# A change to a kernel

A Trainium2 kernel in Tile. Each change is traced through the code before it is run; then its result is given, and at the end why.

## The inputs

From the reference program:

~~~python
D_MODEL = 1024
BATCH = 1
SEQ = 1024
DEPTH = 1
D_MIX = 2 * D_MODEL
ATTN_WIDTH = D_MIX // 2
SB_HEAD_DIM = 64
SB_HEADS = ATTN_WIDTH // SB_HEAD_DIM
SB_BLOCK = 128
SSD_WIDTH = D_MIX - ATTN_WIDTH
SSD_HEAD_DIM = 64
SSD_HEADS = SSD_WIDTH // SSD_HEAD_DIM
SSD_GROUPS = 2
SSD_STATE = 128
SSD_CONV_K = 4
SSD_CHUNK = 128
SSD_CONV_CH = SSD_WIDTH + 2 * SSD_GROUPS * SSD_STATE
IN_SPLITS = (ATTN_WIDTH, ATTN_WIDTH, ATTN_WIDTH, SSD_WIDTH, SSD_WIDTH,
             SSD_GROUPS * SSD_STATE, SSD_GROUPS * SSD_STATE, SSD_HEADS)
D_IN = sum(IN_SPLITS)
MEM_LEN = 256
XA_HEADS = 4
XA_HEAD_DIM = D_MODEL // XA_HEADS
D_FF = 2816
EPS = 1e-6
kernel_name = "hybrid_sb_ssd_macaron_layer"
_drawn_inputs = setup_inputs
def setup_inputs(seed: int = 0) -> dict:
    key = jax.random.key(seed)
    ks = iter(jax.random.split(key, 40))
    def w(shape, fan_in):
        return jax.random.normal(next(ks), (DEPTH,) + shape, jnp.float32) * fan_in ** -0.5
    def gain(n):
        return 1.0 + 0.02 * jax.random.normal(next(ks), (DEPTH, n), jnp.float32)
    x = jax.random.normal(next(ks), (BATCH, SEQ, D_MODEL), jnp.float32)
    mem = jax.random.normal(next(ks), (BATCH, MEM_LEN, D_MODEL), jnp.float32)
    dt0 = jnp.exp(jax.random.uniform(next(ks), (DEPTH, SSD_HEADS), jnp.float32,
                                     math.log(1e-3), math.log(1e-1)))
    dt_bias = dt0 + jnp.log(-jnp.expm1(-dt0))
    a_log = jnp.log(jax.random.uniform(next(ks), (DEPTH, SSD_HEADS), jnp.float32, 1.0, 16.0))
    return {
        "x": x, "mem": mem,
        "ffn1_pre_g": gain(D_MODEL),
        "ffn1_w_gu": w((D_MODEL, 2 * D_FF), D_MODEL),
        "ffn1_w_down": w((D_FF, D_MODEL), D_FF),
        "ffn1_post_g": gain(D_MODEL),
        "mix_pre_g": gain(D_MODEL),
        "w_in": w((D_MODEL, D_IN), D_MODEL),
        "conv_w": w((SSD_CONV_K, SSD_CONV_CH), SSD_CONV_K),
        "conv_b": 0.02 * jax.random.normal(next(ks), (DEPTH, SSD_CONV_CH), jnp.float32),
        "dt_bias": dt_bias,
        "a_log": a_log,
        "d_skip": 1.0 + 0.1 * jax.random.normal(next(ks), (DEPTH, SSD_HEADS), jnp.float32),
        "ssd_norm_g": gain(SSD_WIDTH),
        "attn_norm_g": gain(ATTN_WIDTH),
        "w_out": w((D_MIX, D_MODEL), D_MIX),
        "mix_post_g": gain(D_MODEL),
        "xa_pre_g": gain(D_MODEL),
        "mem_g": gain(D_MODEL),
        "xa_wq": w((D_MODEL, D_MODEL), D_MODEL),
        "xa_wkv": w((D_MODEL, 2 * D_MODEL), D_MODEL),
        "xa_wo": w((D_MODEL, D_MODEL), D_MODEL),
        "xa_post_g": gain(D_MODEL),
        "ffn2_pre_g": gain(D_MODEL),
        "ffn2_w_gu": w((D_MODEL, 2 * D_FF), D_MODEL),
        "ffn2_w_down": w((D_FF, D_MODEL), D_FF),
        "ffn2_post_g": gain(D_MODEL),
    }
def setup_inputs(seed=0):
    import zlib
    import numpy as np
    out = dict(_drawn_inputs(seed))
    spreads = {}
    factors = {'ffn1_pre_g': 3.666,
     'ffn1_post_g': 5.249,
     'mix_pre_g': 3.197,
     'conv_b': 3.94,
     'ssd_norm_g': 5.686,
     'attn_norm_g': 5.826,
     'mix_post_g': 4.117,
     'xa_pre_g': 4.922,
     'mem_g': 3.336,
     'xa_post_g': 17.598,
     'ffn2_pre_g': 30.755,
     'ffn2_post_g': 45.034,
     'd_skip': 8.0}
    for name, (base, spread) in spreads.items():
        noise = np.random.default_rng([zlib.crc32(name.encode()), seed]).standard_normal(out[name].shape)
        drawn = base * np.exp(spread * noise) if base else spread * noise
        out[name] = __import__('jax').numpy.asarray(drawn.astype(out[name].dtype))
    for name, factor in factors.items():
        out[name] = (out[name] * factor).astype(out[name].dtype)
    return out
~~~

## The kernel

This version passes the check below. Parts that the changes do not touch are left out, as marked.

~~~python
from contextlib import ExitStack, contextmanager
import numpy as np
import concourse.bacc as bacc
import concourse.bass as bass
import concourse.tile as tile
from concourse import mybir
from concourse.bass_utils import run_bass_kernel_spmd
F32 = mybir.dt.float32
F32R = mybir.dt.float32r
BF16 = mybir.dt.bfloat16
AF = mybir.ActivationFunctionType
ALU = mybir.AluOpType
AX = mybir.AxisListType
PSUM = bass.MemoryType.PSUM
P = 128
S = 1024
H = 512
KT = 8
D_MODEL = 1024
NFF = 22
MEM = 256
EPS = 1e-6
BIG = 131072.0
PARAMS = [
# ... lines 25 to 31 stand in the diff
for _n, _w in PARAMS:
    PCOL[_n] = (_c, _w)
    _c += _w
NPAR = _c
CONST_N = 128 * 5
NOSYNC = mybir.DependencyInfo(mybir.DependencyClass.NoSync, mybir.DependencyReason.DATA)
class Kern:
    def __init__(self, nc, tc, ap):
        self.nc, self.tc, self.ap = nc, tc, ap
        self.uid = 0
        self.clock = 0.0
# ... lines 43 to 47 left out
    def nm(self, base):
        self.uid += 1
        return f"{base}_{self.uid}"
    def t(self, pool, shape, dt, tag, bufs=None):
        kw = {} if bufs is None else {"bufs": bufs}
        return pool.tile(shape, dt, tag=tag, name=self.nm(tag), **kw)
    @contextmanager
    def pools(self, tag, left, right):
        with ExitStack() as st:
            def pool(n, **kw):
                return st.enter_context(
                    self.tc.tile_pool(name=self.nm(tag + n), bufs=1, reuse_waits="tile", **kw)
                )
            yield [pool(n) for n in left] + [pool(n, side="right") for n in right] + [pool("ps", space=PSUM)]
    def par(self, name, i=0, n=1):
        c, _ = PCOL[name]
        return self.params[:, c + i : c + i + n]
    def _after(self, ins, prev):
        self.tc.add_manual_dep(ins, prev.name, NOSYNC, reason="order on TensorE")
    def _pe(self, inst, cost):
        ins = inst.ins
        if self.floating is not None:
            if self.floating:
                self._after(ins, self.floating[-1])
            self.floating.append(ins)
# ... lines 73 to 91 left out
    def mm(self, out, lhsT, rhs, start, stop):
        n = 1
        for d in out.shape[1:]:
            n *= d
        dt = rhs.dtype
        cost = n * 0.422 * (4 if dt == F32 else 1)
        if dt == F32R and n < 256:
            cost = 213.0
        self._pe(self.nc.tensor.matmul(out, lhsT, rhs, start=start, stop=stop), cost)
    def tr(self, out, src, ident=None):
        self._pe(self.nc.tensor.transpose(out, src, self.ident if ident is None else ident), 109.0)
    @contextmanager
    def pinned(self, at):
        self.floating = []
        yield
        if self.floating:
            self.pins.append((at, self.floating[0]))
        self.floating = None
    @staticmethod
    def run_all(gen):
        for _ in gen:
            pass
    def merge(self, a, ta, b, tb):
        ca = cb = 0.0
        live = [True, True]
        while live[0] or live[1]:
            i = 0 if live[0] and (not live[1] or ca * tb <= cb * ta) else 1
            t0 = self.clock
            try:
                next((a, b)[i])
            except StopIteration:
                live[i] = False
            d = self.clock - t0
            if i == 0:
                ca += d
            else:
                cb += d
    def wtile(self, src, gain):
# ... lines 130 to 132 left out
        if gain is not None:
            nc.gpsimd.tensor_tensor(
                out=raw, in0=raw, in1=gain.unsqueeze(2).to_broadcast([P, KT, P]), op=ALU.mult
            )
        hi = self.t(self.wp, [P, KT, P], F32R, "whi", bufs=3)
        lo = self.t(self.wp, [P, KT, P], F32R, "wlo", bufs=3)
        self.split(hi, lo, raw)
        return hi, lo
    def wstream(self, srcs, ahead=1):
        q = []
        srcs = list(srcs)
        while srcs or q:
            while srcs and len(q) <= ahead:
                q.append(self.wtile(*srcs.pop(0)))
            yield q.pop(0)
    def split(self, hi, lo, src, eng=None):
        self.kp(self.nc.scalar.copy(hi, src))
        self.kp(
            (eng or self.nc.vector).tensor_tensor(out=lo, in0=src, in1=hi.bitcast(F32), op=ALU.subtract)
        )
    def mm3(self, ps, pairs, first=True, last=True):
        n = len(pairs)
        for i, (wh, wl, xh, xl) in enumerate(pairs):
            self.mm(ps, wh, xh, first and i == 0, False)
            self.mm(ps, wh, xl, False, False)
            self.mm(ps, wl, xh, False, last and i == n - 1)
    def proj(self, w, hh):
        wh, wl = w
        ps = self.t(self.mmp, [P, H], F32, "mm")
# ... lines 162 to 167 left out
    def kvproj(self, w, mh, ml):
        wh, wl = w
        ps = self.t(self.mmp, [P, H], F32, "mm")[:, 0:MEM]
# ... lines 171 to 178 left out
    def proj_now(self, w, hh):
        g = self.proj(w, hh)
        while True:
            try:
                next(g)
            except StopIteration as e:
                return e.value
    def rms_cols(self, groups, c, ones=None, r2=None):
        nc = self.nc
        ps = self.t(self.msp, [P, H], F32, "ms", bufs=1)
        nb = 0
        for accs in groups:
            for b in range(accs[0].shape[1] // P):
                for i, acc in enumerate(accs):
                    self.mm(
# ... lines 194 to 217 left out
        ps = self.t(pool, [P, H], F32, tag, bufs=1)
# ... lines 219 to 239 left out
    def post(self, hh, gname, r2, out=None, step=None, cs=slice(0, H)):
# ... lines 241 to 248 left out
        def cols():
# ... lines 250 to 308 left out
    def rows_of(self, c, tag, pool, bufs=1):
# ... lines 310 to 319 left out
    def down(self, blocks, halves, first, cs=slice(0, H)):
# ... lines 321 to 344 left out
    def ffn(self, wgu, wdn, gpre, gpost, out=None, begin=None):
        nc = self.nc
        with self.pools("ff", ["a"], ["f"]) as (sp, fp, dnp):
            self.fp, self.dp, self.db, self.dnp = fp, fp, 4, dnp
            self.new_F()
            g = self.par(gpre, 0, 8)
            NB = NFF // 2
            def gate(ps, hh):
                t = self.t(sp, [P, H], F32, "ft", bufs=2)
                nc.vector.tensor_tensor(out=t, in0=ps, in1=self.R[hh], op=ALU.mult)
                nc.scalar.activation(t, t, AF.Silu)
                return t
            def up(t, ps):
                nc.vector.tensor_tensor(out=t, in0=t, in1=ps, op=ALU.mult)
                hi = self.t(sp, [P, H], F32R, "hhi", bufs=7)
                lo = self.t(sp, [P, H], F32R, "hlo", bufs=7)
                self.split(hi, lo, t, nc.gpsimd)
                return hi, lo
            def one(f, hh, act):
                t = gate(self.proj_now(next(W), hh), hh)
                act[(f, hh)] = up(t, self.proj_now(next(W), hh))
            def both(f, act):
                w = next(W)
                ts = [gate(self.proj_now(w, hh), hh) for hh in range(2)]
                w = next(W)
# ... lines 370 to 385 left out
            else:
                w = [self.wtile(*W[0])]
                begin(0)
                w.append(self.wtile(*W[1]))
                begin(1)
                w.append(self.wtile(*W[2]))
                ts = []
                for hh in range(2):
                    t = gate(self.proj_now(w[0], hh), hh)
                    act[(0, hh)] = up(t, self.proj_now(w[1], hh))
                    ts.append(gate(self.proj_now(w[2], hh), hh))
                W = self.wstream(W[3:])
                w = next(W)
# ... lines 399 to 425 left out
            else:
                for c in range(2):
                    cs = slice(c * 256, c * 256 + 256)
                    self.down(last, [1], False, cs)
                    self.run_later(float("inf"))
                    self.post(1, gpost, self.C[1], out, cs=cs, step=None if c else 600)
    def ssd(self):
        nc, ap = self.nc, self.ap
        g = self.par("mix_pre_g", 0, 8)
        with self.pools("ss", ["a"], ["b"]) as (ep, sp, pp):
            def evac(ps, u, hh):
                nc.vector.tensor_tensor(out=u[:, hh * H : (hh + 1) * H], in0=ps, in1=self.R[hh], op=ALU.mult)
            def conv(u, ti, out):
                nc.scalar.activation(
                    out, u, AF.Identity, scale=self.par("conv_w", 4 * ti + 3), bias=self.par("conv_b", ti)
                )
                for k in range(3):
                    o = out[:, 3 - k : S]
                    nc.vector.scalar_tensor_tensor(
                        out=o, in0=u[:, 0 : S - 3 + k], scalar=self.par("conv_w", 4 * ti + k), in1=o,
                        op0=ALU.mult, op1=ALU.add,
# ... lines 447 to 450 left out
            def conv_tile(w, ti, tag, bufs):
                u = self.t(ep, [P, S], F32, "u", bufs=2)
                for hh in range(2):
                    evac((yield from self.proj(w, hh)), u, hh)
# ... lines 455 to 457 left out
            def z_tile(w):
                out = self.t(ep, [P, S], F32, "zs", bufs=3)
                for hh in range(2):
                    evac((yield from self.proj(w, hh)), out, hh)
                return out
            def dt_weights():
                raw = self.t(ep, [P, KT, 16], F32, "dtraw")
                nc.sync.dma_start(out=raw, in_=ap["w_dt"])
                nc.gpsimd.tensor_tensor(
                    out=raw, in0=raw, in1=g.unsqueeze(2).to_broadcast([P, KT, 16]), op=ALU.mult
                )
                w2 = self.t(ep, [P, KT, 32], F32R, "dtw")
                self.split(w2[:, :, 0:16], w2[:, :, 16:32], raw)
                return w2
            def dt_half(w2, dtT, hh):
                ps = self.t(self.mmp, [32, H], F32, "mm")
                for k in range(KT):
                    self.mm(ps, w2[:, k, :], self.XH[hh][k], k == 0, False)
                    self.mm(ps, w2[:, k, :], self.XL[hh][k], False, k == KT - 1)
                nc.vector.tensor_tensor(
                    out=dtT[:, hh * H : (hh + 1) * H], in0=ps, in1=self.R[hh][0:32, :], op=ALU.mult
                )
            def dt_cols(dtT):
                pt = self.t(self.msp, [P, 8, 32], F32, "ms", bufs=1)
                for c in range(8):
                    self.tr(pt[:, c, :], dtT[:, c * P : (c + 1) * P], self.ident[0:32, 0:32])
                sb = self.t(ep, [P, 8, 32], F32, "dtw")
# ... lines 485 to 487 left out
                ln, adt = tmp[1][:, 0], tmp[1][:, 1]
                nc.vector.tensor_tensor(out=x, in0=sb[:, :, 0:16], in1=sb[:, :, 16:32], op=ALU.add)
                nc.vector.tensor_tensor(
                    out=x, in0=x,
                    in1=self.par("dt_bias", 0, 16).unsqueeze(1).to_broadcast([P, 8, 16]), op=ALU.add,
                )
                nc.scalar.activation(ex, x, AF.Abs)
                nc.scalar.activation(ex, ex, AF.Exp, scale=-1.0)
                nc.vector.tensor_scalar(out=u, in0=ex, scalar1=1.0, scalar2=None, op0=ALU.add)
                nc.scalar.activation(ln, u, AF.Ln)
                nc.vector.tensor_scalar(out=u, in0=u, scalar1=-1.0, scalar2=None, op0=ALU.add)
                nc.vector.tensor_scalar(out=m, in0=u, scalar1=0.0, scalar2=None, op0=ALU.is_equal)
                nc.vector.tensor_tensor(out=ln, in0=ln, in1=m, op=ALU.add)
                nc.vector.tensor_tensor(out=u, in0=u, in1=m, op=ALU.add)
                nc.vector.reciprocal(u, u)
                nc.vector.tensor_tensor(out=ln, in0=ln, in1=u, op=ALU.mult)
                nc.vector.tensor_tensor(out=ln, in0=ln, in1=ex, op=ALU.mult)
                dt = self.t(sp, [P, 8, 16], F32, "dt")
                nc.vector.scalar_tensor_tensor(
                    out=dt, in0=x, scalar=0.0, in1=ln, op0=ALU.max, op1=ALU.add
                )
                a = self.t(sp, [P, 16], F32, "dta")
                nc.scalar.activation(a, self.par("a_log", 0, 16), AF.Exp)
                nc.vector.scalar_tensor_tensor(
# ... lines 512 to 521 stand in the diff
                for c in range(8):
                    cs = slice(c * P, (c + 1) * P)
                    ps = self.t(pp, [P, 2, P], F32, "seg", bufs=2)
                    self.mm(ps[:, 0, :], Bt[:, cs], Ct[:, cs], True, True)
# ... lines 526 to 552 stand in the diff
                    self.tr(xp[:, i * P : (i + 1) * P], xs[i][:, cs])
                xdt = self.t(sp, [P, 4, 64], F32, "xdt", bufs=2)
                nc.vector.tensor_tensor(
                    out=xdt, in0=xp[:, :].rearrange("p (h d) -> p h d", h=4),
# ... lines 557 to 578 stand in the diff
                Sn = None
                if c < 7:
                    sps = self.t(pp, [P, 4, 64], F32, "st", bufs=1)
                    self.mm(sps, Bl[:, c, :], xdec, True, True)
                    Sn = self.t(sp, [P, 4, 64], F32, "S", bufs=2)
                    if St is None:
# ... lines 585 to 591 stand in the diff
                    o = yp[(h % 2) * 64 : (h % 2) * 64 + 64, h // 2, :]
                    self.mm(o, xdt[:, h, :], M[:, h, :], True, St is None)
                    if St is not None:
                        self.mm(o, St[:, h, :], CE[:, h, :], False, True)
                for i in range(2):
                    nc.vector.scalar_tensor_tensor(
                        out=xs[i][:, cs], in0=xs[i][:, cs], scalar=self.par("d_skip", 2 * qd + i),
                        in1=yp[:, i, :], op0=ALU.mult, op1=ALU.add,
                    )
                return Sn
# ... lines 602 to 609 stand in the diff
                    for n, (qd, c) in enumerate(order):
                        cur, nxt = nxt, None
                        if n < 15:
                            nxt = early(*order[n + 1])
                            yield
                        St = chunk(qd, c, None if c == 0 else St, *cur)
                        if c == 7:
                            ready.append(qd)
                        gates()
                        yield
            ready, yacc = [], []
            def gates():
                while ready and ("z", ready[0]) in env:
                    qd = ready.pop(0)
                    if qd % 2 == 0:
                        if qd == 2:
                            group_norm(0)
                        yacc[:] = [self.t(sp, [P, H], F32, f"yacc{hh}") for hh in range(2)]
                    gate(qd)
            def gate(qd):
                xs, zs = env["x", qd], env["z", qd]
                silu(zs)
                for hh in range(2):
                    hsl = slice(hh * H, (hh + 1) * H)
                    for i in range(2):
                        o = zs[i][:, hsl]
                        nc.gpsimd.tensor_tensor(out=o, in0=o, in1=xs[i][:, hsl], op=ALU.mult)
                        nc.sync.dma_start(out=self.mix_d[8 + 2 * qd + i][:, hsl], in_=o)
                        if qd % 2 == 0 and i == 0:
                            nc.scalar.square(yacc[hh], o)
                        else:
                            sq = self.t(self.tp, [P, H], F32, f"sq{i}")
                            nc.scalar.square(sq, o)
                            nc.vector.tensor_tensor(out=yacc[hh], in0=yacc[hh], in1=sq, op=ALU.add)
            def group_norm(gr):
                c = self.norm_c[gr] = self.t(self.rp, [P, 8], F32, f"cy{gr}")
                self.rms_cols([[y] for y in yacc], c, ones=self.ones512)
            def mem_prep():
                mh = [self.t(sp, [P, 4, MEM], F32R, "xs", bufs=4) for _ in range(2)]
                ml = [self.t(ep, [P, 4, MEM], F32R, "u", bufs=2) for _ in range(2)]
                keep = self.t(sp, [P, S], F32, "Ct", bufs=2)
                acc, rm = keep[:, 0:MEM], keep[:, MEM : 2 * MEM]
                for q in range(2):
                    raw = self.t(self.wp, [P, 4, MEM], F32, "wraw", bufs=2)
                    nc.sync.dma_start(out=raw, in_=ap["memT"][:, 4 * q : 4 * q + 4, :])
                    for i in range(4):
                        if q == 0 and i == 0:
                            nc.scalar.square(acc, raw[:, 0, :])
                        else:
                            sq = self.t(self.tp, [P, H], F32, f"sq{i % 2}")[:, 0:MEM]
                            nc.scalar.square(sq, raw[:, i, :])
                            nc.gpsimd.tensor_tensor(out=acc, in0=acc, in1=sq, op=ALU.add)
                    self.split(mh[q], ml[q], raw)
                return mh, ml, acc, rm
            def keys(n0, n1):
                mh, ml, acc, rm = env["mem"]
# ... lines 666 to 669 left out
                for n in range(n0, n1):
                    ps = yield from self.kvproj(next(W), mh, ml)
# ... lines 672 to 674 left out
                    nc.vector.tensor_tensor(out=t, in0=ps, in1=rm, op=ALU.mult)
                    i = n % 2
                    if i == 0:
                        env["ko"] = self.t(sp, [P, 4, MEM], F32R, "Bt")
                    o = env["ko"]
                    self.split(o[:, i, :], o[:, 2 + i, :], t)
                    if i == 1:
                        for j in range(2):
                            nc.gpsimd.dma_start(out=self.kv_d[n // 2][j], in_=o[:, 2 * j : 2 * j + 2, :])
            env = {}
            gm = self.par("mem_g", 0, 8)
# ... lines 686 to 691 stand in the diff
                ):
                    out = []
                    if kind == "z":
                        for i in range(2):
                            out.append((yield from z_tile(next(W))))
                    elif kind == "x":
                        for i in range(2):
                            out.append((yield from conv_tile(next(W), 2 * n + i, "xs", 4)))
                        silu(out)
                    else:
                        out.append((yield from conv_tile(next(W), 9, "Bt", 1)))
                        out.append((yield from conv_tile(next(W), 11, "Ct", 2)))
                        silu(out)
                    env[kind, n] = out
                    if (kind, n) == ("z", 2):
                        env["mem"] = mem_prep()
                yield from keys(0, 5)
            us = [self.t(ep, [P, S], F32, "u", bufs=2) for _ in range(2)]
            us.append(self.t(sp, [P, S], F32, "Ct", bufs=2))
            us.append(self.t(sp, [P, S], F32, "xs", bufs=4))
            outs = [
                self.t(sp, [P, S], F32, tag, bufs=n) for tag, n in (("Bt", 1), ("Ct", 2), ("xs", 4), ("xs", 4))
            ]
            dtT = self.t(ep, [P, S], F32, "zs", bufs=3)[0:32, :]
            dtw = dt_weights()
            for i in range(4):
                evac(self.proj_now(next(W), 0), us[i], 0)
            dt_half(dtw, dtT, 0)
            for i, ti in enumerate((8, 10, 0, 1)):
# ... lines 721 to 728 stand in the diff
                    env["dt"] = dt_cols(dtT)
# ... lines 730 to 737 stand in the diff
            group_norm(1)
    def attention(self):
        nc, ap = self.nc, self.ap
        g = self.par("mix_pre_g", 0, 8)
        with self.pools("at", ["a"], []) as (sp, pp):
            turn = [0]
            def tr_tile(shape):
                turn[0] ^= 1
                if turn[0]:
                    return self.t(pp, shape, F32, "tr", bufs=1)
                return self.t(self.msp, shape, F32, "ms", bufs=1)
            oacc = self.t(sp, [64, S], F32, "oacc")
            gm = self.par("mem_g", 0, 8)
# ... lines 751 to 754 left out
            def inproj(p):
                QS = [self.t(sp, [P, S], F32R, "qs", bufs=3) for _ in range(2)]
                KH = [self.t(sp, [P, S], F32R, "kh", bufs=3) for _ in range(2)]
                KL = [self.t(sp, [P, S], F32R, "kl", bufs=3) for _ in range(2)]
                V = [self.t(sp, [P, 8, P], F32R, "v", bufs=3) for _ in range(2)]
                heads[p] = (QS, KH, KL, V)
                def evac(ps, hh):
                    t = self.t(sp, [P, H], F32, "ev", bufs=2)
                    nc.vector.tensor_tensor(out=t, in0=ps, in1=self.R[hh], op=ALU.mult)
                    return t
                def vtr(hh, t):
# ... lines 766 to 769 left out
                    for a in range(2):
                        self.split(
                            V[a][:, 4 * hh : 4 * hh + 4, 0:64], V[a][:, 4 * hh : 4 * hh + 4, 64:128], src[:, a]
                        )
                def qevac(t, sl):
                    for a in range(2):
                        src = t[a * 64 : a * 64 + 64, :]
                        dh, dl = QS[a][0:64, sl], QS[a][64:128, sl]
                        nc.scalar.copy(dh, src)
                        nc.vector.tensor_tensor(out=dl, in0=src, in1=dh.bitcast(F32), op=ALU.subtract)
                def kevac(t, sl):
                    for a in range(2):
                        src = t[a * 64 : a * 64 + 64, :]
                        nc.scalar.copy(KH[a][0:64, sl], src)
                        nc.scalar.copy(KH[a][64:128, sl], src)
# ... lines 785 to 788 left out
                h0, h1 = slice(0, H), slice(H, S)
                wq = next(W)
                qevac(evac((yield from self.proj(wq, 0)), 0), h0)
                qevac(evac((yield from self.proj(wq, 1)), 1), h1)
                wk = next(W)
                kevac(evac((yield from self.proj(wk, 0)), 0), h0)
                wv = next(W)
                tv = []
                for hh in range(2):
                    tv.append(evac((yield from self.proj(wv, hh)), hh))
                last = self.proj(wk, 1)
                for n in range(6):
                    next(last)
# ... lines 802 to 805 left out
                kevac(evac((yield from last), 1), h1)
            def scores(p, a, c):
                QS, KH, KL = (x[a] for x in heads[p][:3])
                A = []
                for i in (2 * c, 2 * c + 1):
# ... lines 811 to 815 left out
                    for s0, s1 in ((0, w0), (w0, Wd)):
# ... lines 817 to 819 left out
                        z = self.t(pp, [P, H], F32, "z", bufs=2)
                        last = s1 == Wd
                        self.mm(z[:, 0:n], q, KH[:, s0:s1], True, False)
                        self.mm(z[:, 0:n], q, KL[:, s0:s1], False, not last)
                        if last:
                            self.mm(z[:, n - P : n], self.identb, self.maskb, False, True)
                        nc.scalar.activation(nb[:, s0:s1], z[:, 0:n], AF.Sigmoid, scale=-0.125)
                        nc.scalar.activation(be[:, s0:s1], z[:, 0:n], AF.Sigmoid, scale=0.125)
                    nc.gpsimd.memset(nb[:, Wd : Wd + 1], 1.0)
                    nc.vector.tensor_tensor_scan(
                        out=nb[:, 0:Wd][:, ::-1], data0=nb[:, 0:Wd][:, ::-1], data1=nb[:, 0:Wd][:, ::-1],
                        initial=1.0, op0=ALU.mult, op1=ALU.bypass,
                    )
                    (nc.gpsimd if i % 2 == 0 else nc.vector).tensor_tensor(
                        out=be[:, 0:Wd], in0=be[:, 0:Wd], in1=nb[:, 1 : Wd + 1], op=ALU.mult
                    )
                    A.append(be)
                    yield
                return A
            def finish(p, a, c, av):
                tl = self.t(self.tp, [P, H], F32, "sq0")[0:64, 0:256]
                o = self.t(sp, [64, 256], F32, "o", bufs=2)
                nc.scalar.copy(tl, av[64:128, :])
                nc.vector.tensor_tensor(out=o, in0=av[0:64, :], in1=tl, op=ALU.add)
                csl = slice(c * 256, (c + 1) * 256)
# ... lines 845 to 847 left out
                else:
                    nc.scalar.square(tl, o)
                    nc.gpsimd.tensor_tensor(out=oacc[:, csl], in0=oacc[:, csl], in1=tl, op=ALU.add)
            box = {}
            def transpose(p, a, c, A, jj):
# ... lines 853 to 856 left out
                first = 1 if edge else 0
# ... lines 858 to 860 left out
                for n in range(first, 4):
                    b = 2 * jj + 1 - n // 2
                    self.tr(tr[:, n, :], A[n % 2][:, b * P : (b + 1) * P])
                self.split(ath[:, first:4, :], atl[:, first:4, :], tr[:, first:4, :])
                def prod():
                    V = heads[p][3][a]
                    if jj == 0:
                        box["av"] = self.t(pp, [P, 256], F32, "av", bufs=1)
                    av = box["av"]
                    for j in range(2):
                        x = slice(2 - 2 * j, 4 - 2 * j)
                        for src in (ath, atl):
                            self.mm(
# ... lines 874 to 885 left out
            def values(p, a, c, A):
                for jj in range(c + 1):
                    prods.append((p, transpose(p, a, c, A, jj)))
                    yield
                    yield from drain(2)
            def units(p):
                for a in range(2):
                    for c in range(4):
                        A = yield from scores(p, a, c)
                        if pend:
                            yield from values(*pend.pop())
                        pend.append((p, a, c, A))
            def mem_prep():
                m = [self.t(sp, [P, 4, MEM], F32R, tag, bufs=3) for tag in ("qs", "kh", "kl", "v")]
                for q in range(2):
                    for i in range(2):
                        raw = self.t(sp, [P, 2, MEM], F32, "ev", bufs=2)
                        nc.sync.dma_start(out=raw, in_=ap["memT"][:, 4 * q + 2 * i : 4 * q + 2 * i + 2, :])
                        self.split(m[q][:, 2 * i : 2 * i + 2, :], m[2 + q][:, 2 * i : 2 * i + 2, :], raw)
# ... lines 905 to 928 left out
            def tail():
                yield from units(7)
                yield from values(*pend.pop())
                yield from drain(0)
# ... lines 933 to 941 left out
    def mix_out(self):
        nc, ap = self.nc, self.ap
        with self.pools("mo", ["a"], ["f"]) as (sp, fp, dnp):
# ... lines 945 to 951 left out
            def load(kt, hh):
                raw = self.t(sp, [P, H], F32, "oraw", bufs=2)
                nc.sync.dma_start(out=raw, in_=self.mix_d[kt][:, hh * H : (hh + 1) * H])
                hi = self.t(sp, [P, H], F32R, "ohi", bufs=11)
# ... lines 956 to 973 left out
            for n, (hh, part) in enumerate(passes):
# ... lines 975 to 977 left out
                for d0 in range(0, 8, 2):
                    ws = [next(W), next(W)]
                    ps = {}
                    for kk in range(2):
                        for j in range(2):
# ... lines 983 to 993 left out
                            if part and kk == 0:
                                nc.vector.tensor_tensor(out=F, in0=ps[j], in1=R[0], op=ALU.mult)
                            else:
                                t = self.t(self.tp, [P, H], F32, "sq0")
                                nc.vector.tensor_tensor(out=t, in0=ps[j], in1=R[1 if part else 2], op=ALU.mult)
                                nc.gpsimd.tensor_tensor(out=F, in0=F, in1=t, op=ALU.add)
# ... lines 1000 to 1010 left out
    def xattn(self):
        nc, ap = self.nc, self.ap
        g = self.par("xa_pre_g", 0, 8)
        with self.pools("xf", ["a", "b"], ["f"]) as (sp, sp2, fp, pp):
            self.fp = fp
# ... lines 1016 to 1024 left out
            def qproj(s):
                hh = s // 4
                q[s] = []
                for i in range(2):
                    ps = yield from self.proj(next(W), hh)
                    hi = self.t(sp, [P, H], F32R, "qh", bufs=4)
                    lo = self.t(sp, [P, H], F32R, "ql", bufs=4)
                    t = self.t(self.tp, [P, H], F32, f"sq{i}")
                    nc.vector.tensor_tensor(out=t, in0=ps, in1=self.R[hh], op=ALU.mult)
                    self.split(hi, lo, t, nc.gpsimd)
                    q[s].append((hi, lo))
            def scores(s):
                KH, KL = K[s]
                p[s] = []
                for tb in range(4):
                    ts_ = slice(tb * P, (tb + 1) * P)
                    ps = self.t(pp, [P, 512], F32, "dn", bufs=3)[:, 0:MEM]
# ... lines 1042 to 1044 left out
                    nc.vector.reduce_max(out=mx, in_=ps, axis=AX.X)
                    nc.vector.tensor_scalar(out=mx, in0=mx, scalar1=-0.0625, scalar2=None, op0=ALU.mult)
                    e = self.t(sp, [P, MEM], F32, "p", bufs=4)
                    nc.scalar.activation(e, ps, AF.Exp, bias=mx, scale=0.0625, accum_out=sm)
                    nc.vector.reciprocal(sm, sm)
                    nc.vector.tensor_scalar(out=e, in0=e, scalar1=sm, scalar2=None, op0=ALU.mult)
                    p[s].append(e)
                    yield
            def values(s):
                VH, VL = V[s]
                pT = [[self.t(sp, [P, H], F32R, f"pt{n}{m}", bufs=1) for m in range(2)] for n in range(2)]
                for tp in range(2):
                    tr = self.t(pp, [P, 2, 256], F32, "tr", bufs=1)
# ... lines 1058 to 1060 left out
                    c = slice(tp * 256, tp * 256 + 256)
                    for m in range(2):
                        self.split(pT[0][m][:, c], pT[1][m][:, c], tr[:, m, :])
                    yield
                for i in range(2):
                    ps = self.t(pp, [P, H], F32, "dn", bufs=3)
                    c = slice(i * P, (i + 1) * P)
                    self.mm3(ps, [(VH[:, m, c], VL[:, m, c], pT[0][m], pT[1][m]) for m in range(2)])
                    hi = self.t(sp if s % 4 < 2 else sp2, [P, H], F32R, "oh", bufs=4)
                    lo = self.t(sp if s % 4 < 2 else sp2, [P, H], F32R, "ol", bufs=4)
                    self.split(hi, lo, ps)
                    o[s // 4].append((hi, lo))
                    yield
            def zip_(*gens):
                gens = list(gens)
                while gens:
                    for x in list(gens):
                        try:
                            next(x)
# ... lines 1080 to 1086 left out
            def out_copy(ps, hh):
                F = self.t(fp, [P, H], F32, f"F{len(self.F[hh])}")
                nc.scalar.copy(F, ps)
                self.F[hh].append(F)
# ... lines 1091 to 1094 left out
            self.merge(scores(0), 2600, qproj(1), 8300)
            for s in range(8):
# ... lines 1097 to 1099 left out
                if s == 4:
                    self.F[0] = []
                    for d in range(8):
                        ps = self.t(self.mmp, [P, H], F32, "mm")
                        self.run_all(out_part(ps, next(W), 0, 0, 8))
# ... lines 1105 to 1111 left out
                if s < 7:
                    step = zip_(values(s), scores(s + 1))
                    if s < 6:
                        self.merge(step, 6100, qproj(s + 2), 8300)
# ... lines 1116 to 1119 left out
            ws = [next(W), next(W)]
            ps = [self.t(self.mmp, [P, H], F32, "mm") for _ in range(2)]
            v = values(7)
            next(v)
            next(v)
# ... lines 1125 to 1127 left out
            for d in range(8):
# ... lines 1129 to 1131 left out
                else:
                    x = self.t(self.mmp, [P, H], F32, "mm")
                    self.run_all(out_part(x, next(W), 1, 0, 8))
# ... lines 1135 to 1137 left out
    def run(self):
        nc, tc, ap = self.nc, self.tc, self.ap
        with tc.tile_pool(name="const", bufs=1) as cp, tc.tile_pool(name="state", bufs=1, reuse_waits="tile") as xp, \
                tc.tile_pool(name="rp", bufs=1) as rp, tc.tile_pool(name="tp", bufs=1) as tp, \
                tc.tile_pool(name="wp", bufs=1, reuse_waits="tile") as wp, \
                tc.tile_pool(name="mmp", bufs=3, space=PSUM) as mmp, \
                tc.tile_pool(name="msp", bufs=1, space=PSUM) as msp:
            self.rp, self.tp, self.mmp, self.msp = rp, tp, mmp, msp
            self.params = self.t(cp, [P, NPAR], F32, "params")
            nc.sync.dma_start(out=self.params, in_=ap["params"])
            self.XH = [[self.t(xp, [P, H], F32R, f"xh{hh}{d}") for d in range(KT)] for hh in range(2)]
            self.xp, self.wp = xp, wp
            self.XL = [[self.xl(hh, F32R) for d in range(KT)] for hh in range(2)]
            self.R, self.C = [None, None], [None, None]
            self.ident = self.t(cp, [P, P], F32, "ident")
            self.tri = self.t(cp, [P, P], F32, "tri")
            self.ones = self.t(cp, [P, 1], F32, "ones")
            self.ones512 = self.t(cp, [P, 1], F32, "ones512")
            self.sutri = self.t(cp, [P, P], F32R, "sutri")
            self.onesr = self.t(cp, [P, P], F32R, "onesr")
            self.identb = self.t(cp, [P, P], BF16, "identb")
            self.maskb = self.t(cp, [P, P], BF16, "maskb")
            self.eps = self.t(cp, [P, 1], F32, "eps")
            nc.gpsimd.memset(self.eps, EPS)
            nc.gpsimd.memset(self.ones, 1.0 / D_MODEL)
            nc.gpsimd.memset(self.ones512, 1.0 / 512.0)
            self.one = self.onesr.bitcast(F32)
            nc.gpsimd.memset(self.one, 1.0)
            def consts():
                cst = self.t(self.fp, [P, 4, P], F32, "rpost")
                nc.sync.dma_start(out=cst, in_=ap["consts"])
                nc.scalar.copy(self.ident, cst[:, 0, :])
                nc.scalar.copy(self.tri, cst[:, 1, :])
                nc.scalar.copy(self.sutri, cst[:, 2, :])
                nc.scalar.copy(self.identb, cst[:, 0, :])
                nc.scalar.copy(self.maskb, cst[:, 3, :])
                for n in ("ffn1_post_g", "ffn2_post_g"):
                    g = self.par(n, 0, 8)
                    nc.vector.tensor_scalar(out=g, in0=g, scalar1=0.5, scalar2=None, op0=ALU.mult)
            def load_x(hh):
                accs = self.new_accs()
                for d in range(KT):
                    x = self.F[hh][d]
                    nc.sync.dma_start(out=x, in_=ap["xT"][d, :, hh * H : (hh + 1) * H])
                    self.split(self.XH[hh][d], self.XL[hh][d], x)
                    self.sumsq(accs, d, x)
                return accs
            def begin(step):
                if step == 0:
# ... lines 1187 to 1193 left out
            ]
            self.norm_c = {}
            self.mix_d = [tc.dram_tile([P, S], F32, name=f"mix{i}") for i in range(16)]
            self.ffn(ap["w_gu1"], ap["w_dn1"], "ffn1_pre_g", "ffn1_post_g", begin=begin)
            self.ssd()
            self.attention()
            self.mix_out()
            self.xattn()
            self.ffn(ap["w_gu2"], ap["w_dn2"], "ffn2_pre_g", "ffn2_post_g", ap["out"])
def _consts():
    i = np.arange(P)
    ident = (i[:, None] == i[None, :]).astype(np.float32)
    tri = (i[:, None] <= i[None, :]).astype(np.float32)
# ... lines 1207 to 1212 stand in the diff
    return np.ascontiguousarray(np.stack([r[:, :, c : c + P].transpose(1, 0, 2) for c in cols]))
def _dtiles(w):
    k = w.shape[0]
    return np.ascontiguousarray(w.reshape(k // 256, 2, P, 4, 256).transpose(0, 3, 2, 1, 4))
def _cols(v):
    return v.reshape(-1, P).T
def _layout(inp):
    a = {n: np.asarray(v) for n, v in inp.items()}
    x = a["x"][0].T.reshape(KT, P, S)
# ... lines 1222 to 1232 stand in the diff
            par.append(_cols(v))
    gu_cols = [o + f * P for f in range(NFF) for o in (0, NFF * P)]
    qkv = [o + p * P for p in range(8) for o in (0, 1024, 2048)]
    zc, xc, bc, cc = 3072, 4096, 5120, 5376
    ssd = 2 * [bc, cc, xc, xc + P]
    for c, n in ((xc, 1), (zc, 0), (bc, 0), (xc, 2), (zc, 1), (xc, 3), (zc, 2), (zc, 3)):
        ssd += [bc + P, cc + P] if c == bc else [c + (2 * n + i) * P for i in range(2)]
    w_in = a["w_in"][0]
    return {
        "xT": np.ascontiguousarray(x),
        "memT": np.ascontiguousarray(m),
        "params": np.ascontiguousarray(np.concatenate(par, axis=1)),
# ... lines 1245 to 1248 left out
        "w_dt": np.ascontiguousarray(w_in[:, 5632:].reshape(KT, P, 16).transpose(1, 0, 2)),
        "w_qkv": _tiles(w_in, qkv),
        "w_out": np.concatenate([_tiles(a["w_out"][0][i : i + 1024], [d * P for d in range(8)]) for i in (0, 1024)]),
# ... lines 1252 to 1267 left out
def kernel(**inputs):
# ... lines 1269 to 1271 left out
    out = np.asarray(r.results[0]["out_h"]).reshape(D_MODEL, S)
    return np.ascontiguousarray(out.T).reshape(1, S, D_MODEL)
~~~

## The check

Each version is built for the chip and then run in the instruction-level simulator with its race detector on. The run must end, and the outputs must be finite and agree with the reference within bounds. A version can fail by a data race, a semaphore race, a deadlock, NaN or inf, wrong values, a read of memory that it has not written, or a refusal by the build. The simulator fills memory that was never written with NaN and refuses most reads of bytes that still belong to an earlier tile. Tile gives a tile its slot at its first write; tiles of one tag take their slots in the order in which the code first writes them, while other ready work may be reordered; a deadlock over slots is found when the kernel is built.

## Change 1, to the kernel above

~~~diff
--- before.py
+++ after.py
@@ -25,7 +25,7 @@
     ("ffn1_pre_g", 8), ("ffn1_post_g", 8), ("mix_pre_g", 8), ("mix_post_g", 8),
     ("xa_pre_g", 8), ("mem_g", 8), ("xa_post_g", 8), ("ffn2_pre_g", 8), ("ffn2_post_g", 8),
     ("attn_norm_g", 8), ("ssd_norm_g", 8), ("conv_w", 48), ("conv_b", 12), ("d_skip", 8),
-    ("dt_bias", 16), ("a_log", 16),
+    ("dt_bias", 16), ("a_log", 16), ("sel", 10),
 ]
 PCOL = {}
 _c = 0
@@ -512,10 +512,29 @@
                     out=adt, in0=dt, scalar=-1.0, in1=a[:, :].unsqueeze(1).to_broadcast([P, 8, 16]),
                     op0=ALU.mult, op1=ALU.mult,
                 )
-                ah = self.t(sp, [P, 8, 16], F32R, "adth")
-                al = self.t(sp, [P, 8, 16], F32R, "adtl")
-                self.split(ah, al, adt)
-                return dt, ah, al
+                wide = self.t(ep, [P, 8, 4, 8, 4], F32, "zs", bufs=3)
+                nc.gpsimd.memset(wide, 0.0)
+                for n in range(4):
+                    nc.vector.tensor_copy(wide[:, :, :, n, :], adt.rearrange("p c (q h) -> p c q h", q=4))
+                wide = wide.rearrange("p c q n h -> p c (q n h)")
+                hi = self.t(ep, [P, 8, P], F32R, "zs", bufs=3)
+                row = self.t(sp, [P, 8, P], F32R, "csr")
+                col = self.t(sp, [P, 8, P], F32R, "csc")
+                for b in range(2):
+                    ps = self.t(self.msp, [P, 4, P], F32, "ms", bufs=1)
+                    for c in range(4):
+                        self.mm(ps[:, c, :], wide[:, 4 * b + c, :], self.tri, True, True)
+                    self.split(hi[:, 4 * b : 4 * b + 4, :], row[:, 4 * b : 4 * b + 4, :], ps)
+                for i, o in ((3, col), (0, row)):
+                    nc.vector.tensor_scalar(
+                        out=o, in0=row.bitcast(F32), scalar1=self.par("sel", i + 1), scalar2=self.par("sel", i + 2),
+                        op0=ALU.mult, op1=ALU.add,
+                    )
+                    nc.vector.scalar_tensor_tensor(
+                        out=o, in0=hi.bitcast(F32), scalar=self.par("sel", i), in1=o.bitcast(F32),
+                        op0=ALU.mult, op1=ALU.add,
+                    )
+                return dt, row, col
             def bc(Bt, Ct):
                 cbm = self.t(sp, [P, 8, P], F32, "cbm")
                 Bl = self.t(sp, [P, 8, P], F32, "Bl")
@@ -526,27 +545,29 @@
                     self.tr(ps[:, 1, :], Bt[:, cs])
                     nc.vector.tensor_tensor(out=cbm[:, c, :], in0=ps[:, 0, :], in1=self.tri, op=ALU.mult)
                     nc.scalar.copy(Bl[:, c, :], ps[:, 1, :])
+                    yield
                 return Ct, cbm, Bl
-            tri4 = self.tri[:, :].unsqueeze(1).to_broadcast([P, 4, P])
             def early(qd, c):
                 hs = slice(4 * qd, 4 * qd + 4)
-                xs, (Ct, cbm, Bl), (dt, ah, al) = env["x", qd], env["g", qd // 2], env["dt"]
-                rh = self.t(sp, [P, 4, P], F32R, "rh", bufs=2)
-                rl = self.t(sp, [P, 4, P], F32R, "rl", bufs=2)
-                for r, a in ((rh, ah), (rl, al)):
-                    nc.gpsimd.tensor_tensor(
-                        out=r, in0=tri4,
-                        in1=a[:, c, hs].bitcast(F32).unsqueeze(2).to_broadcast([P, 4, P]), op=ALU.mult,
-                    )
+                xs, (Ct, cbm, Bl), (dt, row, col) = env["x", qd], env["g", qd // 2], env["dt"]
+                rs = slice(32 * qd, 32 * qd + 16)
+                rb = self.t(sp, [P, 4, P], F32R, "rb", bufs=2)
+                nc.gpsimd.tensor_tensor(
+                    out=rb[rs], in0=row[rs, c, :].bitcast(F32).unsqueeze(1).to_broadcast([16, 4, P]),
+                    in1=self.par("sel", 6, 4)[rs].unsqueeze(2).to_broadcast([16, 4, P]), op=ALU.mult,
+                )
                 seg = self.t(pp, [P, 4, P], F32, "seg", bufs=2)
-                es = self.t(pp, [P, 4, P], F32, "seg", bufs=2)
-                for ps, w in ((seg, self.sutri), (es, self.onesr)):
-                    self.mm(ps, w, rh, True, False)
-                    self.mm(ps, w, rl, False, True)
+                self.mm(seg, col[rs, c, :], rb[rs], True, True)
                 L = self.t(sp, [P, 4, P], F32, "L", bufs=2)
-                E = self.t(sp, [P, 4, P], F32, "E", bufs=2)
                 nc.scalar.activation(L, seg, AF.Exp)
-                nc.scalar.activation(E, es, AF.Exp)
+                E = ed = None
+                if c > 0:
+                    es = self.t(pp, [P, 4, P], F32, "seg", bufs=2)
+                    self.mm(es, self.onesr[32 * qd : 32 * qd + 8, :], rb[32 * qd : 32 * qd + 8], True, True)
+                    E = self.t(sp, [P, 4, P], F32, "E", bufs=2)
+                    ed = self.t(sp, [P, 4, 1], F32, "ed", bufs=2)
+                    nc.scalar.activation(E, es, AF.Exp)
+                    nc.scalar.activation(ed, es[:, :, P - 1 : P], AF.Exp)
                 cs = slice(c * P, (c + 1) * P)
                 xp = self.t(self.msp, [P, 256], F32, "ms", bufs=1)
                 for i in range(2):
@@ -557,22 +578,22 @@
                     in1=dt[:, c, hs].unsqueeze(2).to_broadcast([P, 4, 64]), op=ALU.mult,
                 )
                 M = self.t(sp, [P, 4, P], F32, "M", bufs=2)
-                nc.vector.tensor_tensor(
-                    out=M, in0=L, in1=cbm[:, c, :].unsqueeze(1).to_broadcast([P, 4, P]), op=ALU.mult
+                nc.vector.scalar_tensor_tensor(
+                    out=M, in0=L, scalar=1.0, in1=cbm[:, c, :].unsqueeze(1).to_broadcast([P, 4, P]),
+                    op0=ALU.min, op1=ALU.mult,
                 )
-                CE = xdec = None
+                xdec = None
                 if c > 0:
-                    CE = self.t(sp, [P, 4, P], F32, "CE", bufs=2)
                     nc.vector.tensor_tensor(
-                        out=CE, in0=E, in1=Ct[:, cs].unsqueeze(1).to_broadcast([P, 4, P]), op=ALU.mult
+                        out=E, in0=E, in1=Ct[:, cs].unsqueeze(1).to_broadcast([P, 4, P]), op=ALU.mult
                     )
                 if c < 7:
                     xdec = self.t(sp, [P, 4, 64], F32, "xdec", bufs=2)
                     nc.gpsimd.tensor_tensor(
                         out=xdec, in0=xdt, in1=L[:, :, P - 1 : P].to_broadcast([P, 4, 64]), op=ALU.mult
                     )
-                return E, xdt, M, CE, xdec
-            def chunk(qd, c, St, E, xdt, M, CE, xdec):
+                return ed, xdt, M, E, xdec
+            def chunk(qd, c, St, ed, xdt, M, CE, xdec):
                 xs, Bl = env["x", qd], env["g", qd // 2][2]
                 cs = slice(c * P, (c + 1) * P)
                 yp = self.t(pp, [P, 2, P], F32, "y", bufs=1)
@@ -585,7 +606,7 @@
                         nc.vector.tensor_copy(Sn, sps)
                     else:
                         nc.gpsimd.tensor_tensor(
-                            out=Sn, in0=St, in1=E[:, :, P - 1 : P].to_broadcast([P, 4, 64]), op=ALU.mult
+                            out=Sn, in0=St, in1=ed.to_broadcast([P, 4, 64]), op=ALU.mult
                         )
                         nc.vector.tensor_tensor(out=Sn, in0=Sn, in1=sps, op=ALU.add)
                 for h in range(4):
@@ -602,8 +623,7 @@
             def chunks():
                 for gr in range(2):
                     if gr:
-                        env["g", gr] = bc(*env["bc", gr])
-                        yield
+                        env["g", gr] = yield from bc(*env["bc", gr])
                     order = [(2 * gr + n // 8, n % 8) for n in range(16)]
                     nxt = early(*order[0])
                     yield
@@ -686,6 +706,10 @@
             W = self.wstream(
                 [(ap["w_ssd"][i], g) for i in range(24)] + [(ap["w_kv"][i], gm) for i in range(8)]
             )
+            def fill_some(gen, n):
+                for _ in range(n):
+                    next(gen)
+                    yield
             def inproj():
                 for kind, n in (
                     ("x", 1), ("z", 0), ("bc", 1), ("x", 2), ("z", 1), ("x", 3), ("z", 2), ("z", 3)
@@ -721,8 +745,6 @@
                 evac(self.proj_now(next(W), 1), us[i], 1)
                 if i == 0:
                     dt_half(dtw, dtT, 1)
-                if i == 3:
-                    env["g", 0] = bc(*outs[0:2])
                 conv(us[i], ti, outs[i])
                 if i == 1:
                     silu(outs[0:2])
@@ -730,8 +752,9 @@
             silu(outs[2:4])
             env["x", 0] = outs[2:4]
             fill = inproj()
-            for _ in range(8):
-                next(fill)
+            def first():
+                env["g", 0] = yield from bc(*outs[0:2])
+            self.merge(first(), 3000, fill_some(fill, 12), 1730 * 12 / 2)
             self.merge(chunks(), 68000, fill, 130000)
             gates()
             self.run_all(keys(5, 8))
@@ -1207,6 +1230,13 @@
     sut = (i[:, None] > i[None, :]).astype(np.float32)
     mask = np.where(i[None, :] >= i[:, None], np.float32(-BIG), np.float32(0.0)).astype(np.float32)
     return np.ascontiguousarray(np.stack([ident, tri, sut, mask], axis=1))
+def _select():
+    i = np.arange(P) % 32
+    n = i // 4
+    cols = [n == 0, n == 1, (n == 2) | (n == 3), n == 2, n == 3, n < 2]
+    cols = [c.astype(np.float32) for c in cols]
+    cols[3], cols[4] = -cols[3], -cols[4]
+    return np.stack(cols + [((i % 4 == h) & (n < 4)).astype(np.float32) for h in range(4)], axis=1)
 def _tiles(w, cols):
     k = w.shape[0]
     r = w.reshape(k // P, P, w.shape[1])
@@ -1222,11 +1252,13 @@
     m = a["mem"][0].T.reshape(KT, P, MEM).transpose(1, 0, 2)
     par = []
     for n, w in PARAMS:
-        v = a[n][0]
+        v = None if n == "sel" else a[n][0]
         if n == "conv_w":
             par.append(v.reshape(4, 12, P).transpose(2, 1, 0).reshape(P, 48))
         elif n == "d_skip":
             par.append(_cols(np.repeat(v, 64)))
+        elif n == "sel":
+            par.append(_select())
         elif n in ("dt_bias", "a_log"):
             par.append(np.tile(v[None, :], (P, 1)))
         else:
~~~

### Trace

1. The hunks in order.
- `PARAMS` gains `("sel", 10)`; `params` widens by ten columns.
- `dt_cols`: `ah`, `al` go; new `wide` and `hi` (tag "zs", bufs=3), `row`, `col` (tags "csr", "csc"), fp32 matmuls against `self.tri` into "ms" PSUM tiles.
- `bc` becomes a generator.
- `early`: `rh`, `rl` go; `rb` is written on partitions `32*qd..32*qd+16`; one matmul for `seg`, one for `es`; new tag "ed".
- `M` becomes `min(L,1)*cbm`; `CE` is formed in place in `E`.
- `chunk` reads `ed`; `chunks` uses `yield from bc`.
- `fill_some` added; the group-0 `bc` is merged with 12 steps of `fill`.
- Host: `_select()` fills "sel".

2. `dt_cols` values. `wide[t,c,q,n,h] = adt[t,c,4q+h]` for n<4, zero for n = 4..7 by the memset. Flattened, column m = 32q+4n+h, 128 wide. `mm(ps[:, c, :], wide[:, 4*b+c, :], self.tri, True, True)` gives `ps[m,t] = Σ_{s≤t} adt[s]`, the inclusive cumulative sum, since `tri[s,t] = s<=t`. Four single matmuls with start=True fill disjoint 128-column parts of one 2 KiB bank. The Trainium skill's "PSUM — Partial Sum Buffer" states that a first matmul clears only bits, so earlier columns keep their data. `split` then leaves hi in `hi` and lo in `row`, b=0 covering chunks 0..3 and b=1 chunks 4..7.

3. The select, with n = (p%32)//4. Columns: sel0=[n==0], sel1=[n==1], sel2=[n∈{2,3}], sel3=−[n==2], sel4=−[n==3], sel5=[n<2]. First trip (i=3): `col = lo*sel4 + sel5 + hi*sel3`, giving rows 1, 1, −hi, −lo for n=0..3. Second trip (i=0): `row = lo*sel1 + sel2 + hi*sel0`, giving hi, lo, 1, 1. Is lo overwritten before `col` uses it? `col` comes first in `((3, col), (0, row))`, so the write to `row` follows the read. Each value is an exact hi, lo or 1.

4. `seg`. `rb[k,h,t] = row[k,c,t]*sel[6+h]`, nonzero only for k%4==h. Contracting 16 rows with `col[k,c,s]` gives hi_t + lo_t − hi_s − lo_s = cs[t] − cs[s]. For s≤t this matches the old `sutri` sum over s<j≤t. For s>t the old value was 0, so L was 1; the new value is positive. With a up to 16 and dt near 0.1 or far above it after the scaled gains, 128 steps sum past 88, so `Exp` can give +inf in `L`. `min(L,1)` brings it to 1 before the product with `cbm`, which is zero there. `xdec` reads column 127 only, where s≤t always. No inf reaches an output, but an inf does stand in `L` on the way.

5. `es`. Rows `32*qd..32*qd+8` are n=0,1, so the ones contraction yields hi_t+lo_t = cs[t] on all partitions; `onesr` is memset over all 128 partitions. `ed` takes column 127 from PSUM, independent of the in-place product in `E`. At c=0, `ed` and `E` are None, and `chunk` touches them only when `St is not None`, which c=0 excludes. `rb` rows outside `rs` are never read.

6. Operand partitions. qd=0,1,2,3 start `col`, `rb`, `onesr` at 0, 32, 64, 96. The Trainium skill's "TensorE: Matmul & The Clock Gate" allows row positions 0/32/64/96 when both operands start there, which they do. The new point is float32r operands with K=16 and K=8 in a row tile at a nonzero position; the Trainium skill does not say whether float32r may be row-tiled. Different row tiles of one tiling mode must not write one bank and quadrant together: `seg` and `es` are separate live tiles of the same row tile, and a reused "seg" slot follows its `Exp` reader. In the GpSimd product both inputs and the output lie on `rs`. Legality stays partly open.

7. Slots of "zs" (3 of 4 KiB). `dtT` takes one; its readers are the transposes at the head of `dt_cols`. `wide` is 8·4·8·4·4 = 4096 bytes and `hi` 4096 bytes, taking the other two. All three are released within `dt_cols`, traced before any `z_tile`. No cycle forms there.

8. Slots of "seg" (2). c=0 takes one tile and c>0 two, each freed by ScalarE `Exp`. `bc` tiles are freed by their own multiply and copy. Nothing holds a slot across a yield.

9. The deferred `bc(0)` against the fill. `first()` reads `outs[0]` ("Bt", bufs=1) and `outs[1]` ("Ct", bufs=2). The fill order is x1, z0, then bc1, which needs the single "Bt" slot. The fill runs exactly 12 steps here, and `merge` continues until both generators end, so `first()` is fully traced before `chunks()` starts. The yields of `proj` lie in omitted lines. The printed `for n in range(6): next(last)` followed by `yield from last` shows at least six yields per projection, so 12 steps cover at most one x tile. Tags used are "u" and a fourth "xs" slot at most; `us[3]` is released after its conv.

10. The fill lead over `chunks`. It grows from 8 to 12 steps, so `env["x",1]` and `env["bc",1]` arrive earlier. Against that, `early` now costs two matmuls where it cost four, 216 each, so 432 less per chunk on the merge clock while the weights stay `68000, 130000`. Does `chunks` outrun the fill and miss a key? Chunk cost: `sps` 256·0.422·4 = 432, eight y matmuls at 216 = 1728, transposes 218, plus 432 = 2810, formerly 3242. Thirty-two chunks total about 88000, above 68000, so the fill remains ahead in ratio. `env["x",1]` is needed after about 7 chunks, 19000, when the fill has run about 36000; two x tiles cost 4·24·216 = 20700. bc1 and x2 are needed near 44000, when the fill has run about 84000 plus its lead of some 7800; four pairs cost 83000. The margin is positive but thin. The "xs" slots for x2 free at `gate(0)`, which needs z0, long traced.

11. Space per partition. Removed: rh, rl 8192, CE 4096, adth, adtl 1024 = 13312 bytes. Added: csr, csc 8192, rb 4096, ed and sel small, about 12400. The total shrinks. PSUM tags are unchanged.

12. Weighing. No fault is certain from the printed lines. Possible ones, by order met: a build refusal of the float32r matmuls at partitions 32..96 or a missing `env` key while tracing (steps 6, 10); a slot cycle from the shifted interleave; the +inf in `L` being flagged (step 4). The riskiest new access is `nc.scalar.activation(L, seg, AF.Exp)` over the unmasked upper half, closed by `op0=ALU.min` with `scalar=1.0` ahead of the multiply by `cbm`. The algebra matches the old form, so the forecast leans to a pass, with the intermediate inf as the main rival.

Verdict before the run: it passes the check (chance of passing: 57 in 100).

### Result

The version produced NaN or inf.

~~~text
NonfiniteError: dt.float32@seg_933_5676_set:[[512, 128], [1, 512]]_acted has 13004 nonfinite elements, 19.842529296875%
~~~

## Trying a fix

Steps 4 and 12 found this: "seg_933" is the input of `nc.scalar.activation(L, seg, AF.Exp)`, and the 13004 nonfinite of 128 × 512 elements (19.84 percent) fit the 32512 places with s>t. `min(L,1)` is too late, so the bound belongs before `Exp`.

~~~diff
--- before.py
+++ after.py
@@ -560,5 +560,6 @@
                 self.mm(seg, col[rs, c, :], rb[rs], True, True)
                 L = self.t(sp, [P, 4, P], F32, "L", bufs=2)
-                nc.scalar.activation(L, seg, AF.Exp)
+                nc.vector.tensor_scalar(out=L, in0=seg, scalar1=0.0, scalar2=None, op0=ALU.min)
+                nc.scalar.activation(L, L, AF.Exp)
                 E = ed = None
                 if c > 0:
~~~

`Exp` now sees at most 0, so it cannot overflow; where s≤t the difference is never above 0 except by rounding, so the clamp keeps its value. `es` holds sums that are at most 0. No tile or byte is added, and "seg" is freed by the Vector read. The main risk left is accuracy: a difference of long cumulative sums may cancel badly, a fault that the stop would have hidden. Chance of passing: 77 in 100.

The patched version passed the check.

The pass bears out clamping `seg` at 0 before `Exp`, and the accuracy feared in the forecast stayed within the check's bounds; the patched version was not run on a chip. The name "seg_933" shows only the tag, which `es` and the tiles of `bc` share; the patch leaves their lines as they were, so the pass points to `seg`. The patch ends the reported fault, since no inf is written to `L`. By the code, `M` and `xdec` keep the same values up to rounding, so the patch only quiets the check and does not mend a wrong result. It gives up the direct ScalarE read of `seg`: `Exp` now waits for a Vector instruction. `op0=ALU.min` in `M` is now redundant and could go back to a plain multiply.

## Why change 1 failed

The rule is the check's own: NaN or inf is a fault, and the run stopped at the activation, before `ALU.min` could act. Before the change, the `self.sutri` operand made the sum 0 for s>t, so the same `Exp` line gave 1 there. By the code, `min` would turn +inf into 1 and `xdec` reads only column 127, so likely only the checker objects.

The trace in hindsight. Step 4 found the overflow and stated it rightly: "No inf reaches an output, but an inf does stand in `L` on the way." Step 12 called the access "closed by `op0=ALU.min` with `scalar=1.0`" and said "No fault is certain from the printed lines." Step 12 did name the intermediate inf as the main rival, but its forecast gave more weight to the values after the clamp. The check lists "NaN or inf" among the faults without limiting it to the outputs. Step 12's "unmasked upper half" is also wrong: `L` has s on the partitions and t along the row, so the unmasked places s>t lie below the diagonal.

The printed inputs made the overflow close to certain. It needs a·Σdt above about 88 within 127 steps, which is a mean dt of about 0.043 at a = 16. The `mix_pre_g` factor 3.197 gives the dt pre-activation a spread near 3, so softplus values far above that are common.

Step 10's "about 88000" is loose: 32·2810 is 89920, and the shorter chunks at c=0 (1080 less) and c=7 (432 less) take off 4·1512 = 6048, which leaves about 83900 for the chunks alone. That is still above 68000, so its conclusion stands. The patched version leaves these costs as they are.

To carry over. When a change moves a triangular mask from before an `Exp` to after it, compute the largest argument in the newly unmasked half; if it can pass about 88, a clamp or a mask has to precede the `Exp`, because this check fails on an inf written on the way.
